# A change to a kernel

A Trainium2 kernel in raw Bass. Each change is traced through the code before it is run; then its result is given, and at the end why.

## The inputs

From the reference program:

~~~python
D_MODEL = 1024
BATCH = 1
SEQ = 256
DEPTH = 2
DEC_BATCH = 8
DEC_SEQ = 4
PAST_LEN = 1024
PAGE_SIZE = 128
N_HEADS = 8
N_KV = 2
HEAD_DIM = 64
GROUP = N_HEADS // N_KV
CMP_LEN = 32
CMP_STRIDE = 16
SEL_BLOCK = 64
N_SEL = 16
WINDOW = 512
Q_BLOCK = 128
ROPE_THETA = 10000.0
SSM_HEADS = 8
SSM_HEAD_DIM = 64
SSM_INNER = SSM_HEADS * SSM_HEAD_DIM
SSM_GROUPS = 2
SSM_STATE = 64
SSM_CONV = 4
SSM_CONV_DIM = SSM_INNER + 2 * SSM_GROUPS * SSM_STATE
SSM_CHUNK = 128
SC_DIM = 512
SC_WIDTH = 3
N_BRANCH = 3
BRANCH_DIM = 512
D_FF = 2816
N_EXPERTS = 8
TOP_K = 2
D_FF_EXPERT = 3584
N_DENSE = (DEPTH + 1) // 2
N_MOE = DEPTH // 2
EPS = 1e-6
NEG_INF = -1e30
FORCED_SCORE = 1e4
Q_DIM = N_HEADS * HEAD_DIM
KV_DIM = N_KV * HEAD_DIM
SPLITS = (Q_DIM, 6 * KV_DIM, 3 * N_HEADS, SSM_INNER, SSM_CONV_DIM, SSM_HEADS, SC_DIM, SC_DIM, SC_DIM, N_BRANCH * D_MODEL)
IN_DIM = sum(SPLITS)
kernel_name = 'nsa_ssd_shortconv_gated_hybrid_step'
~~~

The reference program's inputs, by name, type and shape:

~~~text
x_prompt: float32 [1, 256, 1024]
x_sample: float32 [8, 4, 1024]
cache_nsa_pages: float32 [2, 80, 128, 4, 2, 64]
cache_nsa_window: float32 [2, 8, 512, 2, 2, 64]
state_ssm: float32 [2, 8, 8, 64, 64]
state_ssm_conv: float32 [2, 8, 3, 768]
state_shortconv: float32 [2, 8, 2, 512]
page_table: int32 [8, 8]
norm_mix: float32 [2, 1024]
w_in: float32 [2, 1024, 7200]
q_norm: float32 [2, 64]
k_norm: float32 [2, 3, 64]
w_cmp: float32 [2, 2, 32, 64, 64]
ssm_conv_w: float32 [2, 4, 768]
ssm_conv_b: float32 [2, 768]
ssm_dt_bias: float32 [2, 8]
ssm_a_log: float32 [2, 8]
ssm_d: float32 [2, 8]
ssm_norm: float32 [2, 512]
sc_conv_w: float32 [2, 3, 512]
w_branch: float32 [2, 3, 512, 1024]
w_out: float32 [2, 1024, 1024]
norm_ffn: float32 [2, 1024]
ffn_w_gate: float32 [1, 1024, 2816]
ffn_w_up: float32 [1, 1024, 2816]
ffn_w_down: float32 [1, 2816, 1024]
moe_router: float32 [1, 1024, 8]
moe_w_gate: float32 [1, 8, 1024, 3584]
moe_w_up: float32 [1, 8, 1024, 3584]
moe_w_down: float32 [1, 8, 3584, 1024]
~~~

## The kernel

This version passes the check below. Parts that the changes do not touch are left out, as marked.

~~~python
import math
from contextlib import ExitStack
import numpy as np
import concourse.bass as bass
from concourse import mybir
D, DEPTH = 1024, 2
TP, NB, TD = 256, 8, 4
TS = NB * TD
T = TP + TS
PAST, PAGE, WIN = 1024, 128, 512
NPG = PAST // PAGE
NH, NKV, HD, GRP = 8, 2, 64, 4
# ... lines 13 to 17 left out
P = 128
KD = D // P
HALF = NB // 2
# ... lines 21 to 38 left out
GROUPS = [range(u, u + 2) for u in range(0, 2 * KD, 2)] + [range(u, u + 4) for u in range(2 * KD, 3 * KD, 4)]
# ... lines 40 to 68 left out
def constants():
# ... lines 70 to 72 left out
    c["eps"] = np.full((P, 1), EPS, np.float32)
    c["zero"] = np.zeros((P, 1), np.float32)
    sp = np.zeros((P, 4, P), np.float32)
# ... lines 76 to 78 left out
    c["ones"] = np.ones((P, P), np.float32)
    c["ident"] = eye
    c["head_ones"] = (i[:, None] // HD == np.arange(QT)[None, :] // (QT // 2)).astype(np.float32)
    row_b, row_g, row_r, row_t = i // 32, i // 16 % 2, i // 4 % 4, i % 4
    grp = row_b * 8 + row_g * 4 + row_t
    c["group_sum"] = (grp[:, None] == grp[None, :]).astype(np.float32)
    half = HD // 2
    inv = np.exp(np.float32(-math.log(10000.0)) * np.arange(half, dtype=np.float32) / np.float32(half)).astype(np.float32)
    pos = np.concatenate([np.arange(TP), PAST + np.tile(np.arange(TD), NB)]).astype(np.float32)
    ang = (pos[None, :] * inv[i % half][:, None]).astype(np.float32)
    c["cos"], c["sin"] = np.cos(ang).astype(np.float32), np.where(i[:, None] % HD < half, -np.sin(ang), np.sin(ang)).astype(np.float32)
    c["causal0"] = np.where(i[None, :] <= i[:, None], 0, NEG).astype(np.float32)
    c["causal1"] = np.where(np.arange(TP)[None, :] <= i[:, None] + P, 0, NEG).astype(np.float32)
# ... lines 92 to 94 left out
    c["cmp_mask"] = np.where(vis, 0, NEG).astype(np.float32).reshape(P, -1)
    c["cmp_any"] = vis.any(-1).astype(np.float32)
    tb, tt = np.arange(TS) // TD, np.arange(TS) % TD
    new = [np.where((tb[None, :] == (row_b + HALF * h)[:, None]) & (tt[None, :] <= row_t[:, None]), 0, NEG) for h in range(2)]
    c["new_mask"] = np.concatenate(new, 1).astype(np.float32)
    c["win_mask"] = np.where(np.arange(TD)[None, :] > row_t[:, None], 0, NEG).astype(np.float32)
    c["blk_idx"] = np.broadcast_to(np.arange(1, NMID + 1, dtype=np.float32), (P, NMID))
    c["upto0"] = (i[:, None] <= i[None, :]).astype(np.float32)
    c["decay_mask0"] = ((1 - c["upto0"]) * NEG).astype(np.float32)
    same = tb[:, None] == tb[None, :]
    up = np.zeros((P, TS), np.float32)
    up[:TS] = same & (tt[:, None] <= tt[None, :])
    c["upto2"] = up
    c["decay_mask2"] = ((1 - up) * NEG).astype(np.float32)
    sb = np.zeros((P, TS), np.float32)
    sb[:TS] = same
    c["same2"] = sb
    bc = np.zeros((P, NB), np.float32)
    bc[:TS] = tb[:, None] == np.arange(NB)[None, :]
    c["in_batch"] = bc
    c["iota"] = np.broadcast_to(np.arange(4 * CAP, dtype=np.float32), (P, 4 * CAP))
    c["tok_id"] = (i[:, None] + P * np.arange(3)[None, :]).astype(np.float32)
# ... lines 117 to 128 stand in the diff
for _k, _v in CONST.items():
    CONST_AT[_k] = (_n, _v.shape[1])
    _n += _v.shape[1]
N_CONST = _n
FIRST_CONST = CONST_AT["ones"][0] + CONST_AT["ones"][1]
# ... lines 134 to 142 left out
def build(nc, xT_in, consts, params, wstream, page_table, cmp_pages, slc_pages, win_kT, win_v, win_rows,
          ssm_in, conv_in, sc_in, y_out, kv_out, win_out, ssm_p_out, ssm_s_out, conv_out, sc_out, tok_rows, y_rows):
    f32, i32 = mybir.dt.float32, mybir.dt.int32
    ALU, ACT, AX = mybir.AluOpType, mybir.ActivationFunctionType, mybir.AxisListType
    V, A = nc.vector, nc.scalar
    with ExitStack() as ctx:
# ... lines 149 to 153 left out
        xn_ = sb("xn", KD * T)
        tmp_ = sb("tmp", KD * T)
        oN_ = sb("o_nsa", 4 * T)
        oS_ = sb("o_ssm", 4 * T)
# ... lines 158 to 171 left out
        def view(t, off, *dims):
            n = int(np.prod(dims))
            ap = t[:, off:off + n]
            if len(dims) == 2:
                ap = ap.rearrange("p (a b) -> p a b", b=dims[1])
            elif len(dims) == 3:
                ap = ap.rearrange("p (a b c) -> p a b c", b=dims[1], c=dims[2])
            elif len(dims) == 4:
                ap = ap.rearrange("p (a b c d) -> p a b c d", b=dims[1], c=dims[2], d=dims[3])
            return ap
        xT, xn, tmp = (view(t, 0, KD, T) for t in (xT_, xn_, tmp_))
        oN, oS, oC = (view(t, 0, 4, T) for t in (oN_, oS_, oC_))
        class Region:
            def __init__(self, at):
                self.at = at
            def __call__(self, *dims):
                ap = view(reg, self.at, *dims)
                self.at += int(np.prod(dims))
                assert self.at <= REG, self.at
                return ap
        ra = Region(0)
        qkv = ra(NQKV, T)
# ... lines 194 to 201 stand in the diff
        kx = pages[:, 3 * 4096:].rearrange("p (n k j g c) -> p n k j g c", n=2, k=2, j=JP, g=NKV)
        mx, ssum, rsum, coef = ra(2, GRP), ra(2, GRP), ra(GRP), ra(GRP)
        scratch = ra.at
        rq = view(reg, scratch, 7, T)
        qk_std = view(reg, scratch + 7 * T, 7 * TQ)
# ... lines 207 to 213 left out
        S_s = rs_(PAST + TS)
# ... lines 215 to 227 left out
        xbcp = view(tmp_, 0, 6, XBCW)
        conv_keep = view(std, 0, 6, 3 + NB * 3)
        sc_keep = view(std, 6 * (3 + NB * 3), 4, 2 + NB * 2)
# ... lines 231 to 235 left out
        xbcc = rb(6, T)
# ... lines 237 to 242 left out
        cp = rd(GRP * P)
# ... lines 244 to 250 left out
        hs = rd(NB, GRP, HD)
# ... lines 252 to 254 left out
        early_gates = view(reg, hs_at, 4, T)
# ... lines 256 to 262 left out
        xrow = view(xn_, 0, D)
        res = [view(xn_, D, D), view(oS_, 0, D), view(oC_, 0, D)]
        early, late = view(reg, 0, 3, D), view(reg, 3 * D, 3, D)
# ... lines 266 to 271 left out
        hq = [view(tmp_, r * FCH, FCH) for r in range(4)] + [view(oN_, 0, FCH), view(oN_, FCH, P)]
# ... lines 273 to 277 left out
        def C(name, rows=P):
            a, n = CONST_AT[name]
            return cst[0:rows, a:a + n]
# ... lines 281 to 284 left out
        def bc(ap, axis, n):
            a = ap.unsqueeze(axis)
            shape = list(a.shape)
            shape[axis] = n
            return a.to_broadcast(shape)
        psum = [ctx.enter_context(nc.psum_tensor(f"bank{i}", [P, 512], f32)) for i in range(8)]
        bank_full = [sem(f"bank_full{i}") for i in range(8)]
        bank_free = [sem(f"bank_free{i}") for i in range(8)]
        w_full = [sem(f"w_full{i}") for i in range(RING)]
        w_free = [sem(f"w_free{i}") for i in range(RING)]
# ... lines 295 to 303 stand in the diff
        S = {n: sem(n) for n in names}
        use_of = {}
        moe_base = [0]
        MOE_USES = 24
        assert MOE_USES % 8 == 0
        def filled(key, it=None):
            u = use_of[key]
            n = u // 8 + 1
            return bank_full[u % 8], n if it is None else it * (MOE_USES // 8) + n
# ... lines 313 to 316 left out
        def bank_of(key):
            return psum[use_of[key] % 8]
        def free(key):
            return bank_free[use_of[key] % 8]
# ... lines 321 to 344 left out
        def page_fill(eng, f, back_key):
# ... lines 346 to 348 left out
            first = (hf * HALF + 2 * int(what[3])) * NPG
# ... lines 350 to 360 left out
        def _(pe):
# ... lines 362 to 364 left out
            def bank(key):
                u = uses[0]
                uses[0] += 1
                use_of[key] = u
                if u >= 8:
                    pe.wait_ge(bank_free[u % 8], u // 8)
                return psum[u % 8], bank_full[u % 8]
# ... lines 372 to 383 left out
            def product(key, n, rhs, width=T, w=wblock):
                ps, done = bank(key)
                for k in range(n):
                    wb, release = w()
                    mm = nc.tensor.matmul(ps[:, 0:width], wb, rhs(k), start=(k == 0), stop=(k == n - 1))
                    if release is not None:
                        mm.then_inc(release, 1)
                mm.then_inc(done, 1)
# ... lines 392 to 399 left out
            def spread(key, x):
                ps, done = bank(key)
                for r in range(4):
                    mm = nc.tensor.matmul(ps[:, TQ * r:TQ * r + TQ], C("spread")[:, P * r:P * r + P], x, start=True, stop=True)
                mm.then_inc(done, 1)
            def rms_sum(l, which):
# ... lines 406 to 408 left out
                strip_sums(("ss", l, which), KD, C("ones")[:, 0:QT], square)
                pe.wait_ge(S["inv_ready"], 3 * l + 2 * which + 1)
                spread(("ssb", l, which), std_q)
            def normed_tile(k):
                pe.wait_ge(S["xn_ready"], KD + k + 1)
                return xn[:, k, :]
            ident = C("ident")
            pe.wait_ge(S["const_in"], 16)
            for l in range(DEPTH):
                rms_sum(l, 0)
                def xn_tile(k):
                    pe.wait_ge(S["xn_ready"], KD * 2 * l + k + 1)
                    return xn[:, k, :]
                product(("in", l, 0), KD, xn_tile)
                ps, done = bank(("smallP", l))
                for k in range(KD):
                    mm = nc.tensor.matmul(ps[QT * (k % 4):QT * (k % 4) + QT, 0:T], PR(l, "w_small", 32 * k, 32), xn[:, k, :],
                                          start=(k < 4), stop=(k >= 4))
                mm.then_inc(done, 1)
                product(("in", l, 1), KD, lambda k: xn[:, k, :])
                if l == 0:
                    pe.wait_ge(S["tables_in"], 16)
                pe.wait_ge(S["sT_ready"], l + 1)
                ps, done = bank(("small", l))
                for tt, (t0, n) in enumerate(TILES):
                    mm = nc.tensor.matmul(ps[0:n, 32 * tt:32 * tt + 32], tmp[:, 7, t0:t0 + n], C("stack"), start=True, stop=True)
# ... lines 435 to 450 stand in the diff
                for i in range(7):
                    pe.wait_ge(S["qksq_ready"], 7 * l + i + 1)
                    for r in range(4):
                        mm = nc.tensor.matmul(ps[QT * r:QT * r + QT, TQ * i:TQ * i + TQ], C("head_ones"),
                                              tmp[:, i, TQ * r:TQ * r + TQ], start=True, stop=True)
                mm.then_inc(done, 1)
                product(("in", l, 9), KD, lambda k: xn[:, k, :])
                def rest(i):
                    product(("rest", l, i), KD, lambda k: xn[:, k, :])
                rest(0)
                pe.wait_ge(S["qkv_ready"], l + 1)
                for tt, (t0, n) in enumerate(TILES):
                    ps, done = bank(("vt", l, tt))
                    for br in range(3):
                        mm = nc.tensor.transpose(ps[0:n, br * P:(br + 1) * P], qkv[:, 7 + br, t0:t0 + n], ident)
                    mm.then_inc(done, 1)
                pe.wait_ge(S["qkinv_ready"], l + 1)
                for r in range(4):
                    ps, done = bank(("qkb", l, r))
                    nc.tensor.matmul(ps[:, 0:7 * TQ], C("spread")[:, P * r:P * r + P], qk_std, start=True, stop=True).then_inc(done, 1)
                def compress(hf):
# ... lines 472 to 477 left out
                    for kind in range(2):
# ... lines 479 to 481 left out
                        for a in range(2):
                            for jp in range(JP):
# ... lines 484 to 487 left out
                                if a == 0 and jp == 0:
                                    for (ps, done), n in zip(out, blocks_of):
                                        zero = C("zero").to_broadcast([P, CPG * n + 1])
# ... lines 491 to 512 left out
                nc.tensor.transpose(ps[0:NCP, 0:P], vcTp[:, 0:NCP], ident).then_inc(done, 1)
# ... lines 514 to 562 left out
                pe.wait_ge(S["qbd_ready"], l + 1)
                for hf in range(2):
# ... lines 565 to 577 left out
                    pe.wait_ge(S["pc_ready"], it + 1)
                    ps, done = bank(("imp", l, hf))
                    nc.tensor.matmul(ps[:, 0:NCS], C("group_sum"), S_c[:, 0:NCS], start=True, stop=True).then_inc(done, 1)
                    ps, done = bank(("Tc", l, hf))
                    nc.tensor.transpose(ps[0:NCS, 0:P], S_c[:, 0:NCS], ident).then_inc(done, 1)
                    pe.wait_ge(S["ptc_ready"], it + 1)
# ... lines 584 to 589 left out
                    for o, br, ncol in ((1, 2, WIN), (2, 1, PAST)):
# ... lines 591 to 615 left out
                        pe.wait_ge(S["ss_exp"], 2 * it + o)
# ... lines 617 to 622 left out
                        nc.tensor.transpose(ps[0:TS, 0:P], S_s[:, ncol:ncol + TS], ident).then_inc(done, 1)
                        rest(12 + 5 * hf + 2 * o)
                        pe.wait_ge(S["pts_ready"], 2 * it + o)
# ... lines 626 to 635 left out
                    pe.wait_ge(S["orow_ready"], it + 1)
# ... lines 637 to 641 left out
                def merge_gates(q):
                    for u in GROUPS[q]:
                        product(("gate", l, u), KD, lambda k: xn[:, k, :])
# ... lines 645 to 649 left out
                pe.wait_ge(S["attn_done"], l + 1)
# ... lines 651 to 654 left out
                for c in range(NCHUNK):
# ... lines 656 to 666 left out
                        nc.tensor.matmul(ps[:, 0:w], C("ones", n), decay[0:n, part * 512:part * 512 + w],
                                         start=True, stop=True).then_inc(done, 1)
# ... lines 669 to 674 left out
                    nc.tensor.transpose(ps[0:n, 0:P], xbcc[:, 4, t0:t0 + n], ident).then_inc(done, 1)
                    for g in range(NKV):
                        ps, done = bank(("CB", cc, g))
                        gd = slice(HD * g, HD * g + HD)
                        nc.tensor.matmul(ps[0:n, 0:n], xbcc[gd, 4, t0:t0 + n], xbcc[gd, 5, t0:t0 + n],
                                         start=True, stop=True).then_inc(done, 1)
                    merge_group((3, 5, 7)[c])
                    pe.wait_ge(S["dec_ready"], cc + 1)
                    pe.wait_ge(S["xdt_ready"], cc + 1)
                    if c > 0:
                        pe.wait_ge(S["cp_ready"], 2 * l + c)
# ... lines 686 to 691 left out
                    for j in range(2):
                        for g in range(NKV):
                            for h2 in range(2):
                                hh = g * GRP + 2 * j + h2
# ... lines 696 to 710 left out
                    pe.wait_ge(S["btok_ready"], cc + 1)
                    if c < 2:
# ... lines 713 to 719 left out
                        merge_group((4, 6)[c])
                        if c == 0:
                            pe.wait_ge(S["h_ready"], 2 * l + 1)
# ... lines 723 to 728 stand in the diff
                                    mm = nc.tensor.matmul(ps[HD * g:HD * g + HD, 256 * i:256 * i + 256],
# ... lines 730 to 736 stand in the diff
                pe.wait_ge(S["inv_ready"], 3 * l + 2)
                spread(("yb", l), std_q)
                product(("gate", l, GROUPS[9][1]), KD, lambda k: xn[:, k, :])
                pe.wait_ge(S["oS_ready"], l + 1)
                for u in GROUPS[8]:
                    product(("proj", l, u), 4, lambda k: oS[:, k, :])
                for u in GROUPS[9][2:]:
                    product(("gate", l, u), KD, lambda k: xn[:, k, :])
                for u in GROUPS[9]:
                    product(("proj", l, u), 4, lambda k: oS[:, k, :])
                pe.wait_ge(S["merged_ready"], l + 1)
                for m in range(KD):
                    product(("o", l, m), KD, lambda k: merged[:, k, :])
                rms_sum(l, 1)
                if l == 0:
                    for f in range(NFD):
                        product(("fg", f), KD, normed_tile if f == 0 else lambda k: xn[:, k, :])
                        product(("fu", f), KD, lambda k: xn[:, k, :])
                    pe.wait_ge(*released(("fu", NFD - 1)))
                    for m in range(KD):
                        product(("fd", m), NFD, lambda k: h[:, k, :])
            ps, done = bank(("routerP",))
            for k in range(KD):
                pe.wait_ge(S["xn_ready"], KD * (2 * DEPTH - 1) + k + 1)
                mm = nc.tensor.matmul(ps[QT * (k % 4):QT * (k % 4) + QT, 0:T], PR(k // 4, "router", QT * (k % 4), QT), xn[:, k, :],
# ... lines 762 to 765 left out
            for tt, (t0, n) in enumerate(TILES):
                mm = nc.tensor.matmul(ps[0:n, NE * tt:NE * tt + NE], rT[:, t0:t0 + n], C("stack")[:, 0:NE], start=True, stop=True)
            mm.then_inc(done, 1)
            for tt, (t0, n) in enumerate(TILES):
                for hf in range(2):
                    ps, done = bank(("xtk", tt, hf))
                    for k in range(4):
                        mm = nc.tensor.transpose(ps[0:n, k * P:(k + 1) * P], xn[:, 4 * hf + k, t0:t0 + n], ident)
# ... lines 774 to 776 left out
            for tt, (t0, n) in enumerate(TILES):
                nc.tensor.matmul(ps[:, 0:NE], C("ones", n), mask[0:n, tt, :], start=(tt == 0), stop=(tt == 2))
# ... lines 779 to 781 left out
                    nc.tensor.matmul(o, C("ones")[:, 0:n], mask[:, t2, :], start=(t2 == 0), stop=False)
                mm = nc.tensor.matmul(o, C("before", n)[:, 0:n], mask[0:n, tt, :], start=(tt == 0), stop=True)
# ... lines 784 to 819 left out
                        mm = nc.tensor.transpose(ps[:, (k - k0) * CAP:(k - k0 + 1) * CAP], xrow[0:CAP, c0:c0 + P], C("ident", CAP)[:, 0:CAP])
# ... lines 821 to 967 left out
        def _(pool):
            pool.dma_start(ptab[0:1, :], page_table).then_inc(S["ptab_in"], 16)
            pool.wait_ge(S["ptab_in"], 16)
            def fill(f):
# ... lines 972 to 981 left out
                pool.dma_start(view(pages, at, HALF, WIN),
                             win_kT[l, :, hf * HALF:(hf + 1) * HALF, :]).then_inc(fill_at[f][1], 16)
                for bi in range(HALF):
                    pool.dma_start(view(pages, at + 2048 + bi * 512, 4, P),
# ... lines 986 to 997 left out
            for l in range(DEPTH):
# ... lines 999 to 1012 left out
                pool.dma_start(hs, ssm_in[l]).then_inc(S["hs_in"], 16)
                if l == 0:
                    for f in FILLS[10:13]:
# ... lines 1016 to 1022 stand in the diff
            pool.wait_ge(S["win_done"], 32)
            nc.gpsimd.memset(turn[:, :], 0.0).then_inc(S["turn_ready"], 1)
            pool.wait_ge(S["turn_ready"], 1)
# ... lines 1026 to 1047 left out
        def _(act):
# ... lines 1049 to 1053 left out
            def copy(out, in_):
                return A.activation(out, in_, ACT.Copy)
            def evac(key, out, cols, rows=P, name=None):
# ... lines 1057 to 1061 left out
                copy(out, src).then_inc(free(key), 1)
            def evac_cmp(key, out, prompt=None):
                act.wait_ge(*filled(key))
                ps = bank_of(key)
                last = copy(out, ps[:, 1:2 * (NCS + 1) + 1].rearrange("p (b c) -> p b c", b=2)[:, :, 0:NCS])
# ... lines 1067 to 1069 left out
            def signal(name):
                marks[0] += 1
                k = marks[0] % MARKS
                A.activation(mark[0:1, k:k + 1], eps[0:1, :], ACT.Copy).then_inc(S[name], 1)
            eps = C("eps")
# ... lines 1075 to 1092 left out
            for l in range(DEPTH):
# ... lines 1094 to 1106 left out
                copy(tmp[:, 7, :], bank_of(("smallP", l))[:, 0:T]).then_inc(free(("smallP", l)), 1)
                signal("sT_ready")
# ... lines 1109 to 1111 left out
                copy(small[0:TS, 2, :], ps[0:TS, 64:96]).then_inc(S["small_ready"], 1)
                copy(small[:, 0:2, :], ps[:, 0:64].rearrange("p (a b) -> p a b", a=2)).then_inc(free(("small", l)), 1)
                act.wait_ge(*released(("small", l)))
                A.activation(gates[0:TS, 2, :], small[0:TS, 2, 0:24], ACT.Sigmoid)
# ... lines 1116 to 1125 stand in the diff
                ps = bank_of(("gB", l))
                copy(gB.rearrange("p a b c -> p (a b c)"), ps[:, 0:384]).then_inc(free(("gB", l)), 1)
                qkv_tile(8)
                act.wait_ge(*filled(("qkss", l)))
# ... lines 1130 to 1133 left out
                signal("qkv_ready")
                def rest(i):
# ... lines 1136 to 1141 left out
                    if kind == "x":
                        copy(xbcp[:, j, 3:3 + TP], ps[:, 0:TP])
                        copy(xbcp[:, j, 3 + TP:].rearrange("p (b k) -> p b k", b=NB)[:, :, 3:],
                             ps[:, TP:T].rearrange("p (b k) -> p b k", b=NB)).then_inc(free(key), 1)
                    elif kind == "z":
                        A.activation(oS[:, j, :], ps[:, 0:T], ACT.Silu).then_inc(free(key), 1)
                    elif kind == "c":
                        if j >= 2:
                            act.wait_ge(*released(("rest", l, REST.index(("h", j - 2)))))
                        copy(scc[:, j % 2, :], ps[:, 0:T]).then_inc(free(key), 1)
                    else:
                        copy(oC[:, j, :], ps[:, 0:T]).then_inc(free(key), 1)
# ... lines 1154 to 1156 left out
                signal("vtok_ready")
                for p2 in range(2):
                    for g in range(NKV):
                        for n in range(2):
                            last = copy(kx[HD * p2:HD * p2 + HD, n, 1, :, g, :],
# ... lines 1162 to 1165 left out
                for kind, (o, op) in enumerate(((kvT[0][0], kcTp), (kvT[0][1], vcTp))):
                    for k in range(2):
                        evac_cmp(("cmp", l, 0, kind, k), o[:, 2 * k:2 * k + 2, :], op[:, 0:NCP] if k else None)
                    signal("vcT_ready")
                evac(("vcp", l), vcp[0:NCP, :], P, NCP)
                signal("vc_ready")
                def pair_exp(m):
                    w, nkc = pair_width(m)
                    for g in range(NKV):
                        s = S_p[g][:, 0:GRP * w * nkc].rearrange("p (r k) -> p r k", r=GRP)
                        act.wait_ge(S["smax"], 12 * l + 2 * m + g + 1)
                        for r in range(GRP):
# ... lines 1178 to 1181 left out
                for m in range(6):
                    w, nkc = pair_width(m)
                    if m == CMP1_PAIR:
                        for kind, k in ((0, 0), (0, 1), (1, 0), (1, 1)):
                            evac_cmp(("cmp", l, 1, kind, k), kvT[1][kind][:, 2 * k:2 * k + 2, :])
                        signal("vcT_ready")
# ... lines 1188 to 1191 left out
                    signal("pt_ready")
# ... lines 1193 to 1196 left out
                for hf in range(2):
                    it = 2 * l + hf
                    if hf == 1:
                        act.wait_ge(S["orow_ready"], it)
                    evac(("vct", l, hf), vc[0:NCS, :, :], 512, NCS)
                    signal("vc_ready")
                    act.wait_ge(S["scmax"], it + 1)
                    A.activation(S_c[:, 0:NCS], S_c[:, 0:NCS], ACT.Exp, bias=smx[:, 0:1], accum_out=ssm[:, 0:1]).then_inc(S["sc_exp"], 1)
                    rest(12 + 5 * hf)
                    evac(("Tc", l, hf), PT_c[0:NCS, :], P, NCS)
                    signal("ptc_ready")
                    for o, br, ncol in ((1, 2, WIN), (2, 1, PAST)):
                        act.wait_ge(S["ssmax"], 2 * it + o)
                        A.activation(S_s[:, 0:ncol + TS], S_s[:, 0:ncol + TS], ACT.Exp, bias=smx[:, br:br + 1],
                                     accum_out=ssm[:, br:br + 1]).then_inc(S["ss_exp"], 1)
# ... lines 1212 to 1214 left out
                        evac(("Tn", l, hf, br), PT_s[0:TS, 8, :], P, TS)
                        signal("pts_ready")
                        rest(12 + 5 * hf + 2 * o)
                act.wait_ge(S["attn_done"], l + 1)
                act.wait_ge(S["kv_done"], 16 * (l + 1))
# ... lines 1220 to 1227 stand in the diff
                        if 4 <= v < KD:
                            act.wait_ge(*released(("proj", l, v)))
                        elif v >= KD:
                            act.wait_ge(S["part_sum"], 2 * KD * l + v - KD + 1)
                        A.activation(gate_buffer(u), bank_of(key)[:, 0:T], ACT.Sigmoid).then_inc(free(key), 1)
                sigmoid(0)
                sigmoid(1)
                act.wait_ge(S["xbcc_raw"], l + 1)
                A.activation(xbcc, xbcc, ACT.Silu).then_inc(S["xbcc_ready"], 1)
                sigmoid(2)
                for c in range(NCHUNK):
# ... lines 1239 to 1241 left out
                    if c > 0:
                        sigmoid(2 * c + 2)
                    act.wait_ge(S["tl_sub"], cc + 1)
                    A.activation(tail[0:n, :], tail[0:n, :], ACT.Exp).then_inc(S["tl_ready"], 1)
                    act.wait_ge(S["seg_ready"], cc + 1)
                    A.activation(eB[:, 0:w], eB[:, 0:w], ACT.Exp).then_inc(S["eb_ready"], 1)
                    A.activation(decay[0:n, 0:w], decay[0:n, 0:w], ACT.Exp).then_inc(S["dec_exp"], 1)
                    evac(("btok", cc), btok[0:n, :], P, n)
                    signal("btok_ready")
# ... lines 1251 to 1261 stand in the diff
                rms(l, 1)
                if l == 0:
                    for f in range(NFD):
# ... lines 1265 to 1274 left out
            signal("xtok_ready")
# ... lines 1276 to 1280 left out
            def take(key, out, rows, cols, it):
# ... lines 1282 to 1286 left out
                copy(out, src).then_inc(free(key), 1)
# ... lines 1288 to 1298 left out
            with act.Fori(0, n_it) as it:
                for i in [it * UNROLL + n for n in range(UNROLL)]:
# ... lines 1301 to 1329 left out
                    copy(yS[0:CAP, 0:512], ps[0:CAP, 0:512])
                    copy(yS[0:QT, 512:D], ps[CAP:P, 0:512]).then_inc(free(("dn", 0)), 1)
# ... lines 1332 to 1335 left out
        def _(dve):
# ... lines 1337 to 1341 left out
            def signal(name):
                marks[0] += 1
                k = MARKS + marks[0] % MARKS
                V.memset(mark[0:1, k:k + 1], 0.0).then_inc(S[name], 1)
# ... lines 1346 to 1350 left out
            V.memset(gates, 0.0)
            V.memset(small, 0.0).then_inc(S["zeroed"], 1)
            dve.wait_ge(S["par_in"], 16)
            def rms(l, which, w):
# ... lines 1355 to 1358 left out
                for k in range(KD):
                    V.scalar_tensor_tensor(xn[:, k, :], xT[:, k, :], PR(l, w, k), ps[:, 0:T], ALU.mult, ALU.mult)\
                        .then_inc(S["xn_ready"], 1)
                dve.wait_ge(S["xn_ready"], KD * (2 * l + which + 1))
                give_back(("ssb", l, which))
            for l in range(DEPTH):
# ... lines 1365 to 1370 stand in the diff
                        V.tensor_tensor(rq[:, i, :], rq[:, i, :], C("sin"), ALU.mult)
                        V.tensor_tensor(qkv[:, i, :], qkv[:, i, :], C("cos"), ALU.mult).then_inc(S["rot_cos"], 1)
                        dve.wait_ge(S["rot_cos"], 7 * l + i + 1)
                        last = V.tensor_tensor(qkv[:, i, :], qkv[:, i, :], rq[:, i, :], ALU.add)
# ... lines 1375 to 1383 left out
                signal("qk_ready")
# ... lines 1385 to 1391 left out
                def pair_softmax(m):
# ... lines 1393 to 1395 left out
                    if br == 0:
                        mask = C("cmp_mask")[:, qt * NCP:(qt + 1) * NCP]
                    else:
                        mask = C(("causal0", "causal1")[qt])
                    parts = nkc
                    nr = GRP // parts
                    for g in range(NKV):
                        s = S_p[g][:, 0:GRP * w].rearrange("p (r k) -> p r k", r=GRP)
                        if m:
                            dve.wait_ge(*filled(("T", l, m - 1, g, pair_width(m - 1)[1] - 1)))
                        for part in range(parts):
                            dve.wait_ge(*filled(("S", l, m, g, part)))
                            ps = bank_of(("S", l, m, g, part))
                            V.scalar_tensor_tensor(s[:, part * nr:(part + 1) * nr, :],
                                                   ps[:, 0:nr * w].rearrange("p (r k) -> p r k", r=nr), HD ** -0.5,
                                                   bc(mask, 1, nr), ALU.mult, ALU.add).then_inc(free(("S", l, m, g, part)), 1)
                        dve.wait_ge(*released(("S", l, m, g, parts - 1)))
                        V.tensor_reduce(mx[:, g, :], s, AX.X, ALU.max, negate=True).then_inc(S["smax"], 1)
                def pair_norm(m):
# ... lines 1415 to 1417 left out
                    dve.wait_ge(S["gates_ready"], l + 1)
                    for g in range(NKV):
# ... lines 1420 to 1422 left out
                        gate = gates[:, qt, g * 12:(g + 1) * 12].rearrange("p (r k) -> p r k", k=3)[:, :, br]
# ... lines 1424 to 1426 left out
                        V.tensor_tensor(s, s, bc(coef, 2, w), ALU.mult).then_inc(S["norm_ready"], 1)
# ... lines 1428 to 1474 left out
                last.then_inc(S["qbd_ready"], 1)
                for hf in range(2):
# ... lines 1477 to 1481 left out
                    V.tensor_reduce(smx[:, 0:1], S_c[:, 0:NCS], AX.X, ALU.max, negate=True).then_inc(S["scmax"], 1)
                    rest(12 + 5 * hf)
                    dve.wait_ge(S["sc_exp"], it + 1)
                    link(V.reciprocal(srs[:, 0:1], ssm[:, 0:1]))
                    V.tensor_scalar(S_c[:, 0:NCS], S_c[:, 0:NCS], srs[:, 0:1], None, ALU.mult).then_inc(S["pc_ready"], 1)
# ... lines 1487 to 1499 left out
                    for o, br, ncol in ((1, 2, WIN), (2, 1, PAST)):
# ... lines 1501 to 1516 left out
                        V.tensor_reduce(smx[:, br:br + 1], S_s[:, 0:ncol + TS], AX.X, ALU.max, negate=True).then_inc(S["ssmax"], 1)
                        rest(12 + 5 * hf + 2 * o - 1)
                        rest(12 + 5 * hf + 2 * o)
                        dve.wait_ge(S["ss_exp"], 2 * it + o)
# ... lines 1521 to 1549 left out
                V.tensor_tensor(sp_v, small[:, :, 24:32], bc(PR(l, "dt_bias", 0, NH), 1, 3), ALU.add).then_inc(S["attn_done"], 1)
                dve.wait_ge(S["attn_done"], l + 1)
# ... lines 1552 to 1590 left out
                def merge(q):
                    for u in GROUPS[q]:
                        m = MERGE[u][1]
                        gate = gate_buffer(u)
                        dve.wait_ge(*released(("gate", l, u)))
# ... lines 1596 to 1598 left out
                        V.tensor_tensor(dst, ps[:, 0:T], gate, ALU.mult).then_inc(free(("proj", l, u)), 1)
                        if u >= KD:
# ... lines 1601 to 1605 left out
                            V.tensor_tensor(merged[:, m, :], merged[:, m, :], gate, ALU.add).then_inc(S["part_sum"], 1)
# ... lines 1607 to 1613 left out
                def decay_start(c):
                    n = TILES[c][1]
                    up = C("upto0") if c < 2 else C("upto2", TS)
                    V.tensor_tensor(decay[0:n, 0:NH * n].rearrange("p (h t) -> p h t", h=NH), bc(up, 1, NH),
                                    bc(dta[0:n, c, :], 2, n), ALU.mult).then_inc(S["dD_ready"], 1)
                decay_start(0)
                merge(2)
                for c in range(NCHUNK):
# ... lines 1622 to 1633 left out
                    V.tensor_tensor(tail[0:n, :], acs[0:n, NH:], acs[0:n, 0:NH], ALU.subtract).then_inc(S["tl_sub"], 1)
# ... lines 1635 to 1641 left out
                    V.tensor_tensor(d3, d3, bc(mk, 1, NH), ALU.add).then_inc(S["seg_ready"], 1)
                    dve.wait_ge(*filled(("xtok", cc)))
                    ps = bank_of(("xtok", cc))
                    V.tensor_tensor(xdt[0:n, :].rearrange("p (h d) -> p h d", h=NH), ps[0:n, 0:512].rearrange("p (h d) -> p h d", h=NH),
                                    bc(dt[0:n, c, :], 2, HD), ALU.mult).then_inc(free(("xtok", cc)), 1)
                    dve.wait_ge(*released(("xtok", cc)))
                    dve.wait_ge(S["tl_ready"], cc + 1)
                    V.tensor_tensor(xtl[0:n, :].rearrange("p (h d) -> p h d", h=NH), xdt[0:n, :].rearrange("p (h d) -> p h d", h=NH),
                                    bc(tail[0:n, :], 2, HD), ALU.mult).then_inc(S["xdt_ready"], 1)
                    dve.wait_ge(S["dec_exp"], cc + 1)
                    for g in range(NKV):
                        dve.wait_ge(*filled(("CB", cc, g)))
                        ps = bank_of(("CB", cc, g))
                        V.tensor_tensor(d3[:, 4 * g:4 * g + 4, :], d3[:, 4 * g:4 * g + 4, :],
                                        bc(ps[0:n, 0:n], 1, GRP), ALU.mult).then_inc(free(("CB", cc, g)), 1)
                    dve.wait_ge(*released(("CB", cc, 1)))
                    signal("dec_ready")
                    dve.wait_ge(S["eb_ready"], cc + 1)
                    if c > 0:
                        for g in range(NKV):
                            gd = slice(HD * g, HD * g + HD)
                            last = V.tensor_tensor(cp[gd, 0:GRP * n].rearrange("p (h t) -> p h t", h=GRP),
                                                   bc(xbcc[gd, 5, t0:t0 + n], 1, GRP),
                                                   eB[gd, g * GRP * n:(g + 1) * GRP * n].rearrange("p (h t) -> p h t", h=GRP), ALU.mult)
                        last.then_inc(S["cp_ready"], 1)
                    if c == 2:
                        dve.wait_ge(S["btok_ready"], cc + 1)
                        V.tensor_tensor(bm[0:HD, :, :], bc(btok[0:HD, :], 1, NB), bc(C("in_batch", HD), 2, P), ALU.mult)\
                            .then_inc(S["bm_ready"], 1)
# ... lines 1671 to 1674 left out
                    for g in range(NKV):
                        dve.wait_ge(*filled(("y", cc, g)))
                        ps = bank_of(("y", cc, g))
                        for j in range(2):
                            last = V.scalar_tensor_tensor(xbcc[:, 2 * g + j, t0:t0 + n], xbcc[:, 2 * g + j, t0:t0 + n],
# ... lines 1680 to 1682 left out
                    if c < 2:
                        dve.wait_ge(*filled(("hd", cc)))
                        ps = bank_of(("hd", cc))
                        for g in range(NKV):
                            gd = slice(HD * g, HD * g + HD)
                            new = ps[gd, 0:256].rearrange("p (h d) -> p h d", h=GRP)
                            if c == 0:
                                last = V.tensor_copy(hT[gd, :, :], new)
                            else:
                                e3 = eB[gd, 0:w].rearrange("p (h t) -> p h t", h=NH)[:, 4 * g:4 * g + 4, n - 1]
                                link(V.tensor_tensor(hT[gd, :, :], hT[gd, :, :], bc(e3, 2, HD), ALU.mult))
                                last = V.tensor_tensor(hT[gd, :, :], hT[gd, :, :], new, ALU.add)
                        last.then_inc(free(("hd", cc)), 1)
# ... lines 1696 to 1701 stand in the diff
                            e4 = eB[gd, 0:w].rearrange("p (h b t) -> p h b t", h=NH, b=NB)[:, 4 * g:4 * g + 4, :, TD - 1]
                            last = V.tensor_tensor(hs[gd, :, :, :], hs[gd, :, :, :],
                                                   bc(e4.rearrange("p h b -> p b h"), 3, HD), ALU.mult)
                        link(last)
                        for b2 in range(NB // 2):
                            dve.wait_ge(*filled(("hsd", l, b2)))
                            ps = bank_of(("hsd", l, b2))
                            hv = hs[:, 2 * b2:2 * b2 + 2, :, :]
# ... lines 1710 to 1716 stand in the diff
                ps = bank_of(("yb", l))
                for j in range(4):
                    last = V.scalar_tensor_tensor(oS[:, j, :], oS[:, j, :], PR(l, "ssm_norm", j), ps[:, 0:T], ALU.mult, ALU.mult)
                last.then_inc(S["oS_ready"], 1)
# ... lines 1721 to 1727 left out
                signal("merged_ready")
# ... lines 1729 to 1751 left out
            signal("rT_ready")
            dve.wait_ge(*filled(("router",)))
            ps = bank_of(("router",))
            V.tensor_copy(rl[0:TS, 2, :], ps[0:TS, 16:24])
            V.tensor_copy(rl[:, 0:2, :], ps[:, 0:16].rearrange("p (a b) -> p a b", a=2)).then_inc(free(("router",)), 1)
            dve.wait_ge(*released(("router",)))
            prefer = bc(C("exp_rank"), 1, 3)
            def best(src, sel, m):
                link(V.tensor_reduce(m, src, AX.X, ALU.max))
                link(V.tensor_tensor(sel, src, m.to_broadcast([P, 3, NE]), ALU.is_equal))
# ... lines 1762 to 1810 left out
            def make_pick(i):
                ex = dve.value_load(passes[0:1, bass.ds(i, 1)], min_val=0, max_val=NE - 1)
                slot = dve.value_load(passes[0:1, bass.ds(i + 16, 1)], min_val=0, max_val=3 * CAP)
                for tt, (t0, n) in enumerate(TILES):
                    mine = rank[0:n, tt, bass.ds(ex, 1)]
# ... lines 1816 to 1891 left out
        br = np.stack([blocks(wb[0][head_tiles(np.arange(512))]), blocks(wb[1]), blocks(wb[2])])
# ... lines 1893 to 1996 left out
    return tuple(np.ascontiguousarray(v) for v in (
        y[:TP].reshape(1, TP, D), y[TP:].reshape(NB, TD, D), nsa_p, nsa_s, win_p, win_s, ssm_p, ssm_s,
        conv_p, conv_s, sc_p, sc_s))
~~~

## The check

Each version is built for the chip and then run in the instruction-level simulator with its race detector on. The run must end, and the outputs must be finite and agree with the reference within bounds. A version can fail by a data race, a semaphore race, a deadlock, NaN or inf, wrong values, a read of memory that it has not written, or a refusal by the build. The simulator fills memory that was never written with NaN and refuses most reads of bytes that still belong to an earlier tile.

## Change 1, to the kernel above

~~~diff
--- before.py
+++ after.py
@@ -117,12 +117,6 @@
     c["stack"] = (i[:, None] % QT == np.arange(QT)[None, :]).astype(np.float32)
     c["before"] = (i[:, None] < i[None, :]).astype(np.float32)
     c["exp_rank"] = np.broadcast_to(NE - np.arange(NE, dtype=np.float32), (P, NE))
-    sel = np.zeros((P, 12, P), np.float32)
-    for br in range(3):
-        for r in range(GRP):
-            for g in range(NKV):
-                sel[(g * GRP + r) * 3 + br, br * GRP + r, g * HD:(g + 1) * HD] = 1
-    c["gate_sel"] = sel.reshape(P, -1)
     return c
 CONST = constants()
 CONST_AT, _n = {}, 0
@@ -194,8 +188,8 @@
         vtok = ra(3, 3, P)
         gates = ra(3, 24)
         small = ra(3, 32)
-        gT = ra(TS)
         gB = ra(3, GRP, TS)
+        gX = view(oS_, 0, NKV, 3 * GRP * TS)
         kvT = [(ra(HALF, NCS), ra(HALF, NCS)), (view(oC_, 0, HALF, NCS), view(oC_, HALF * NCS, HALF, NCS))]
         kcTp, vcTp = ra(NCP + 1), ra(NCP + 1)
         vcp = ra(P)
@@ -295,9 +289,9 @@
         pg_full = [sem(f"pg_full{i}") for i in range(6)]
         names = ("const_in par_in tables_in x_in0 x_in1 ptab_in sq_ready xn_ready x_ready small_ready gates_ready qkv_ready qksq_ready "
                  "inv_ready qkinv_ready rot_in0 rot_in1 rot_cos qk_ready vtok_ready vcT_ready vc_ready smax exp_ready norm_ready pt_ready "
-                 "qbd_ready scmax sc_exp pc_ready ptc_ready ssmax ss_exp pts_ready orow_ready gT_ready attn_done "
+                 "qbd_ready scmax sc_exp pc_ready ptc_ready ssmax ss_exp pts_ready orow_ready gX_ready attn_done "
                  "st_in xbcc_raw xbcc_ready cols_ready spa sp_exp ea_ready dD_ready eb_ready seg_ready dec_exp "
-                 "dec_ready tl_sub tl_ready cp_ready xdt_ready btok_ready h_ready bm_ready y_ready ysq_ready "
+                 "dec_ready tl_sub tl_ready cp_ready xdt_ready btok_ready h_ready hs_new bm_ready y_ready ysq_ready "
                  "oS_ready part_sum merged_ready cnt_ready pick_ready table_ready zero_ready "
                  "re_sub re_exp kv_done hp_done hs_done cc_done win_done dve_chain act_chain zeroed y_done "
                  "oC_ready hs_in kxk_ready kxv_ready xtok_ready rows_out idx_ready xrow_in turn_ready rows_ready y_rows_out early_in0 early_in1 early_in2 late_in0 late_in1 late_in2 tile_ready sT_ready rT_ready").split()
@@ -435,16 +429,12 @@
                 mm.then_inc(done, 1)
                 for i in range(2, 5):
                     product(("in", l, i), KD, lambda k: xn[:, k, :])
-                pe.wait_ge(S["gates_ready"], l + 1)
-                ps, done = bank(("gT", l))
-                nc.tensor.transpose(ps[0:24, 0:TS], gates[0:TS, 2, :], C("ident", TS)[:, 0:TS]).then_inc(done, 1)
                 for i in range(5, 8):
                     product(("in", l, i), KD, lambda k: xn[:, k, :])
-                pe.wait_ge(S["gT_ready"], l + 1)
+                pe.wait_ge(S["gX_ready"], l + 1)
                 ps, done = bank(("gB", l))
-                for j in range(12):
-                    mm = nc.tensor.matmul(ps[:, j * TS:(j + 1) * TS], C("gate_sel", 24)[:, j * P:(j + 1) * P],
-                                          gT[0:24, :], start=True, stop=True)
+                for g in range(NKV):
+                    mm = nc.tensor.matmul(ps[HD * g:HD * g + HD, 0:3 * GRP * TS], C("ones", TS)[:, 0:HD], gX[0:TS, g, :], start=True, stop=True)
                 mm.then_inc(done, 1)
                 product(("in", l, 8), KD, lambda k: xn[:, k, :])
                 ps, done = bank(("qkss", l))
@@ -723,6 +713,8 @@
                     else:
                         pe.wait_ge(S["bm_ready"], l + 1)
                         for b2 in range(NB // 2):
+                            if b2 % 2 == 0:
+                                product(("gate", l, GROUPS[8][b2 // 2]), KD, lambda k: xn[:, k, :])
                             ps, done = bank(("hsd", l, b2))
                             for i in range(2):
                                 for g in range(NKV):
@@ -730,7 +722,8 @@
                                                           bm[0:HD, 2 * b2 + i, g * HD:(g + 1) * HD],
                                                           xtl[0:HD, g * 256:(g + 1) * 256], start=True, stop=True)
                             mm.then_inc(done, 1)
-                merge_gates(8)
+                for u in GROUPS[8][2:]:
+                    product(("gate", l, u), KD, lambda k: xn[:, k, :])
                 pe.wait_ge(S["ysq_ready"], l + 1)
                 strip_sums(("yss", l), 4, C("ones")[:, 0:QT], lambda k: tmp[:, k, :])
                 product(("gate", l, GROUPS[9][0]), KD, lambda k: xn[:, k, :])
@@ -1016,7 +1009,7 @@
                         fill(f)
                 pool.wait_ge(S["h_ready"], 2 * l + 2)
                 pool.dma_start(ssm_p_out[l], hT).then_inc(S["hp_done"], 16)
-                pool.wait_ge(S["y_ready"], l + 1)
+                pool.wait_ge(S["hs_new"], l + 1)
                 pool.dma_start(ssm_s_out[l], hs).then_inc(S["hs_done"], 16)
                 pool.wait_ge(S["hp_done"], 16 * (l + 1))
                 pool.wait_ge(S["hs_done"], 16 * (l + 1))
@@ -1116,10 +1109,6 @@
                 A.activation(gates[:, 0:2, :], small[:, 0:2, 0:24], ACT.Sigmoid).then_inc(S["gates_ready"], 1)
                 for i in range(2, 5):
                     qkv_tile(i)
-                act.wait_ge(*filled(("gT", l)))
-                ps = bank_of(("gT", l))
-                copy(gT[0:24, :], ps[0:24, 0:TS]).then_inc(free(("gT", l)), 1)
-                signal("gT_ready")
                 for i in range(5, 8):
                     qkv_tile(i)
                 act.wait_ge(*filled(("gB", l)))
@@ -1220,8 +1209,8 @@
                 A.activation(ea, PR(l, "a_log", 0, NH), ACT.Exp).then_inc(S["ea_ready"], 1)
                 act.wait_ge(S["spa"], l + 1)
                 A.activation(sp_e, sp_e, ACT.Exp, scale=-1.0).then_inc(S["sp_exp"], 1)
-                def sigmoid(q):
-                    for u in GROUPS[q]:
+                def sigmoid(q, first=0, last=4):
+                    for u in GROUPS[q][first:last]:
                         key = ("gate", l, u)
                         act.wait_ge(*filled(key))
                         v = u - 4
@@ -1251,11 +1240,12 @@
                     sigmoid(2 * c + 3)
                 act.wait_ge(S["y_ready"], l + 1)
                 A.activation(tmp[:, 0:4, :], oS, ACT.Square).then_inc(S["ysq_ready"], 1)
+                sigmoid(8, 0, 2)
                 act.wait_ge(*filled(("yss", l)))
                 act.wait_ge(S["cc_done"], 32 * (l + 1))
                 ps = bank_of(("yss", l))
                 A.activation(std_q, ps[:, 0:TQ], ACT.Sqrt, bias=eps, scale=1.0 / SSMI).then_inc(free(("yss", l)), 1)
-                sigmoid(8)
+                sigmoid(8, 2)
                 sigmoid(9)
                 act.wait_ge(S["hs_done"], 16 * (l + 1))
                 act.wait_ge(S["hp_done"], 16 * (l + 1))
@@ -1365,6 +1355,12 @@
                 rms(l, 0, "norm_mix")
                 if l == 0:
                     dve.wait_ge(S["tables_in"], 16)
+                dve.wait_ge(S["gates_ready"], l + 1)
+                for g in range(NKV):
+                    mine = gates[0:TS, 2, 12 * g:12 * g + 12].rearrange("p (r k) -> p k r", k=3)
+                    one = bc(bc(C("ident", TS)[:, 0:TS], 1, GRP), 1, 3)
+                    last = V.tensor_tensor(gX[0:TS, g, :].rearrange("p (k r t) -> p k r t", k=3, r=GRP), bc(mine, 3, TS), one, ALU.mult)
+                last.then_inc(S["gX_ready"], 1)
                 for part, (i0, i1) in enumerate(ROT_PARTS):
                     dve.wait_ge(S[("rot_in0", "rot_in1")[part]], 64 * (l + 1))
                     for i in range(i0, i1):
@@ -1696,6 +1692,7 @@
                         dve.wait_ge(*released(("hd", cc)))
                         signal("h_ready")
                     else:
+                        V.tensor_tensor(oS, oS, xbcc[:, 0:4, :], ALU.mult).then_inc(S["y_ready"], 1)
                         dve.wait_ge(*filled(("hsd", l, 0)))
                         for g in range(NKV):
                             gd = slice(HD * g, HD * g + HD)
@@ -1710,7 +1707,7 @@
                             V.tensor_tensor(hv, hv, ps[:, 0:512].rearrange("p (b h d) -> p b h d", b=2, h=GRP), ALU.add)\
                                 .then_inc(free(("hsd", l, b2)), 1)
                         dve.wait_ge(*released(("hsd", l, 3)))
-                V.tensor_tensor(oS, oS, xbcc[:, 0:4, :], ALU.mult).then_inc(S["y_ready"], 1)
+                        signal("hs_new")
                 dve.wait_ge(*released(("yss", l)))
                 V.reciprocal(std_q, std_q).then_inc(S["inv_ready"], 1)
                 dve.wait_ge(*filled(("yb", l)))
~~~

### Trace

1. Hunks in order.
   - The `gate_sel` constant goes.
   - `gT` (32 columns) leaves the region, and `gX` becomes a view of `oS_` columns 0 to 767.
   - Semaphores: `gX_ready` replaces `gT_ready`, and `hs_new` is added.
   - PE: the `("gT", l)` transpose goes, and the 12 matmuls of `("gB", l)` become 2.
   - PE: gate products 16 and 17 move into the `hsd` loop, while 18 and 19 stay after it.
   - Pool: the `hs` store waits on `hs_new`.
   - ACT: the `gT` evacuation goes, and `sigmoid` takes a range and is split around `yss`.
   - DVE: `gX` is written after `rms(l, 0)`.
   - DVE: the `oS` product with `y_ready` moves before the `hsd` work, and `signal("hs_new")` follows that work.

2. Do the gX values equal the old selection? The old row was `(g * GRP + r) * 3 + br` and the old column block was `br * GRP + r`. The new `mine` is `gates[0:TS, 2, 12g:12g+12]` viewed as k, r, so element (k, r) is column 12g + 3r + k. Multiplying by ident over t gives gate[s] where s = t, else 0. The ones matmul sums 32 rows, which gives gate[t] at column (k·4 + r)·32 + t. The copy into `gB` reads p, a=3, b=4, c=32. For g=1 the output partitions are 64..127, as `g * HD` was. The values agree.

3. Is it legal? `mine` is [32,3,4] and becomes [32,3,4,32]. Ident is [32,32], then [32,4,32], then [32,3,4,32]. The output is [32,3,4,32]. That is three free dimensions; the passing `hs` multiply by `e4` has the same rank with a broadcast end. The inputs are in SBUF from partition 0, so no quadrant mismatch arises. The matmul has lhsT [32,64], rhs [32,384] and output [64,384], which is 1536 bytes and fits the 2 KiB bank. The two starts at partitions 0 and 64 touch disjoint quadrants. The Trainium skill's PSUM page clears written-bits per bank and quadrant, so the second start does not disturb the first.

4. Who has written what gX reads? Ident is loaded with the tables, and DVE passes `tables_in` 16 just before. The gates come from ACT: row block 2 is written first, then blocks 0 and 1 with `gates_ready`. ACT is a FIFO queue, and the removed PE transpose used the same wait. Rows 0..31 of both g halves are written, and exactly those are read. `last.then_inc(gX_ready)` sits on the second op of one FIFO engine, so a value of l+1 covers both.

5. Does gX collide with other users of `oS_`? In this layer the next printed writer is ACT's `Silu` into `oS[:, j, :]`, after its `rest` bank is filled. PE issues `rest(0)` after the gB matmuls, and matmuls complete in program order, so the fill implies gX has been read. Layer 1's write follows layer 0's `proj` matmuls, since DVE consumed every filled `proj` bank in the merges. ACT's `Square` read of `oS` precedes the `yss` release, on which DVE waits. The `res` view belongs to the later MoE part. No overlap is left open in the printed lines.

6. Can DVE's new wait on `gates_ready` close a cycle? PE reaches `small` after `xn_ready` and `sT_ready`, both from work before gX. ACT evacuates `smallP` and `small`, then applies the sigmoids. PE's products 2 to 7 need banks freed by ACT, or by DVE's work before gX. No printed line there needs rotary work from DVE. PE then waits `gX_ready` l+1, which DVE can give. No cycle appears.

7. Removed pieces: the transpose, its bank use, the evacuation and both `gT` waits go together. `use_of` is rebuilt from the PE order, so later keys shift by one use per layer. `filled` computes u // 8 + 1 from the new u. The MoE stride of 24 uses keeps bank numbers stable for any base. The line that sets `base` is left out.

8. Bank walk around hsd. With s for gate 16: hsd0 s+1, hsd1 s+2, gate 17 s+3, hsd2 s+4, hsd3 s+5, gate 18 s+6, gate 19 s+7, yss s+8.
   - yss needs gate 16 free. ACT runs `sigmoid(8, 0, 2)` before waiting for yss, so this holds. Had it stayed behind yss, PE and ACT would stop each other.
   - Next, gate 20 (s+9) needs hsd0, yb (s+10) needs hsd1, and gate 21 (s+11) needs gate 17, all freed.
   - Projections 16..19 (s+12..15) need hsd2, hsd3 and gates 18, 19. The last two come from `sigmoid(8, 2)`.
   - Gates 22 and 23 need yss and gate 20, and gate 20's sigmoid waits `part_sum` 9 (layer 0), given by the merge of u=16.
   - Before s, the y banks are freed by DVE before its hsd wait.

9. Do early sigmoids overwrite live gates? u=16 gives v=12, so the wait is `part_sum` 16l+5, and u=17 gives 16l+6. These are the merges of u=12 and 13. PE's last merge group in chunk 2 is 7, and no merge stands after the hsd block inside the chunk loop, so groups up to 7 should be merged before the y work; their exact lines are left out. The weight stream order stays 16, 17, 18, 19, because the hsd matmuls use no `wblock`.

10. The store of `hs`: DVE waits `released(("hsd", l, 3))`, then signals `hs_new` once per layer. Pool waits l+1, so the read follows all four additions. The new `y_ready` is also raised once per layer, in the c=2 branch. ACT's Square may now write `tmp[:, 0:4, :]` while hsd proceeds. The printed hsd operands are `bm`, `xtl`, `eB` and `hs`. `hs` is shown in the region; the placements of the others are left out, and no printed line puts them in `tmp`.

11. The product `V.tensor_tensor(oS, oS, xbcc[:, 0:4, :], ALU.mult)` now comes close behind the `scalar_tensor_tensor` writes of xbcc tiles 0..3. Is that read ordered? The skill's VectorE page says the pipeline flush does not make a same-engine read-after-write safe. Formerly `released(("hsd", l, 3))` implied that those writes were complete. Now the printed lines between hold no wait. The end of the y block, lines 1680 to 1682, is left out. It must hold the operand continuation and the release of the y bank, with room for a wait on that release. Whether it does cannot be read here, so this is an open exposure, not a finding.

12. Weighing: gate expansion, bank order, gate buffers and the `hs` store all close. The riskiest new access is the moved read of xbcc. The line that would close it is a wait on the y bank's release in the unseen lines, and if it is absent the failure would be a data race. On the printed evidence no fault is established, so the forecast is that the version passes, with that race as the main alternative.

Verdict before the run: it passes the check (chance of passing: 69 in 100).

### Result

The version passed the check.

## Why change 1 passed

A near version deadlocked:

~~~text
DeadlockException: Deadlock detected!
simulate(): machine quiescent with 46 timeline(s) still parked — deadlock:
  core 0 I-11967: parked on SemWait { wait: SyncWait { sync_type: semaphore, id: 115, ant_name: Some("bank_free7"), wait_mode: sem_ge_imm, wait_value: Some(35), wait_reg: None }, receive_overhead_ns: 8 }
  core 0 I-12993: parked on SemWait { wait: SyncWait { sync_type: semaphore, id: 104, ant_name: Some("bank_full4"), wait_mode: sem_ge_imm, wait_value: Some(25), wait_reg: None }, receive_overhead_ns: 4 }
[cut]
~~~

From that version to this one:

~~~diff
--- before.py
+++ after.py
@@ -1210,6 +1210,6 @@
                 act.wait_ge(S["spa"], l + 1)
                 A.activation(sp_e, sp_e, ACT.Exp, scale=-1.0).then_inc(S["sp_exp"], 1)
-                def sigmoid(q):
-                    for u in GROUPS[q]:
+                def sigmoid(q, first=0, last=4):
+                    for u in GROUPS[q][first:last]:
                         key = ("gate", l, u)
                         act.wait_ge(*filled(key))
@@ -1241,9 +1241,10 @@
                 act.wait_ge(S["y_ready"], l + 1)
                 A.activation(tmp[:, 0:4, :], oS, ACT.Square).then_inc(S["ysq_ready"], 1)
+                sigmoid(8, 0, 2)
                 act.wait_ge(*filled(("yss", l)))
                 act.wait_ge(S["cc_done"], 32 * (l + 1))
                 ps = bank_of(("yss", l))
                 A.activation(std_q, ps[:, 0:TQ], ACT.Sqrt, bias=eps, scale=1.0 / SSMI).then_inc(free(("yss", l)), 1)
-                sigmoid(8)
+                sigmoid(8, 2)
                 sigmoid(9)
                 act.wait_ge(S["hs_done"], 16 * (l + 1))
~~~

The fragile place is bank reuse around the moved gate products. From gate 16 at use s, PE takes `hsd` 0 and 1, gate 17, `hsd` 2 and 3, gates 18 and 19, then `("yss", l)` at s+8: the same bank as gate 16. By the code's rule, `pe.wait_ge(bank_free[u % 8], u // 8)`, `yss` cannot start until ACT has freed gate 16.

In the near version ACT waits `filled(("yss", l))` before `sigmoid(8)`, the only code that frees gate 16. PE waits for ACT and ACT for PE. `sigmoid(8, 0, 2)` ahead of that wait breaks the cycle. ACT's earlier `y_ready` wait is met by DVE before `hsd`.

The parked wait `bank_free7` at 35 fits a wait for the release of use 279 (279 // 8 + 1 = 35, 279 % 8 = 7). By the PE order that is `("in", 1, 3)`, whose release Pool awaits at the start of layer 1, so it is not `yss`. In layer 0 gate 16 is use 188 and `yss` use 196, so ACT's wait for `yss` is `bank_full4` at 25 (196 // 8 + 1 = 25, 196 % 8 = 4). The message's `bank_full4` at 25 is that wait, the rest being cut. The message therefore fits the cause, which rests on the bank walk and on the lines that differ.

Before the change all four `hsd` uses preceded gate 16, so `yss` fell on the bank of `hsd` 0, which DVE frees without ACT's `sigmoid(8)`.

The trace in hindsight. The forecast was right. Step 8 decided it: it walked the banks, put `yss` at s+8 on gate 16's bank, and named the deadlock if the sigmoid "had stayed behind yss", which the near version's difference bears out. Step 9 rested on left-out merge lines and step 10 on left-out placements. Step 11 left the moved xbcc read open because lines 1680 to 1682 are not printed; the pass says the race detector found nothing there, though not which line orders it, and it settles nothing about the chip.

To carry over. When products move ahead of others in a round-robin of eight PSUM banks, recount which use lies eight back from each later request, and check that the engine freeing it does not first wait for that later request to be filled.
